# A change to a kernel

A Trainium2 kernel in raw Bass. Each change is traced through the code before it is run; then its result is given, and at the end why.

## The inputs

From the reference program:

~~~python
D_MODEL = 2048
BATCH = 1
SEQ = 256
DEPTH = 1
GRID_W = 64
MIX_WIDTH = D_MODEL
NA_WIDTH = D_MODEL // 4
NA_HEAD_DIM = 64
NA_HEADS = NA_WIDTH // NA_HEAD_DIM
NA_WIN_ROWS = 8
NA_WIN_COLS = 16
RW_WIDTH = 3 * D_MODEL // 8
RW_HEAD_DIM = 64
RW_HEADS = RW_WIDTH // RW_HEAD_DIM
DECAY_LORA = 64
ICLR_LORA = 64
GATE_LORA = 128
RET_WIDTH = MIX_WIDTH - NA_WIDTH - RW_WIDTH
RET_HEAD_DIM = 128
RET_HEADS = RET_WIDTH // RET_HEAD_DIM
RET_CHUNK = 128
NA_IN_COLS = 3 * NA_WIDTH
RW_IN_COLS = 3 * RW_WIDTH + 2 * DECAY_LORA + 2 * ICLR_LORA + GATE_LORA
RET_IN_COLS = 4 * RET_WIDTH
IN_COLS = NA_IN_COLS + RW_IN_COLS + RET_IN_COLS
D_FF = 4 * D_MODEL
NORM_EPS = 1e-6
LNX_EPS = 64e-5
kernel_name = 'hybrid_natten_rwkv7_retention_encoder'
_drawn_inputs = setup_inputs
def setup_inputs(seed: int = 0) -> dict:
    key = jax.random.key(seed)
    ks = jax.random.split(key, 24)
    f32 = jnp.float32
    def nrm(k, shape, scale):
        return jax.random.normal(k, shape, f32) * scale
    def gain(k, shape, base=1.0):
        return base + 0.05 * jax.random.normal(k, shape, f32)
    return {
        'x': nrm(ks[0], (BATCH, SEQ, D_MODEL), 1.0),
        'pre_mix_g': gain(ks[1], (DEPTH, D_MODEL)),
        'w_in': nrm(ks[2], (DEPTH, D_MODEL, IN_COLS), D_MODEL ** -0.5),
        'na_rpb': nrm(ks[3], (DEPTH, NA_HEADS, 2 * NA_WIN_ROWS - 1, 2 * NA_WIN_COLS - 1), 0.5),
        'rw_mu_prev': jax.random.uniform(ks[4], (DEPTH, RW_IN_COLS), f32, 0.0, 0.5),
        'rw_mu_next': jax.random.uniform(ks[5], (DEPTH, RW_IN_COLS), f32, 0.0, 0.5),
        'rw_w0': jax.random.uniform(ks[6], (DEPTH, 2, RW_WIDTH), f32, -4.0, 1.0),
        'rw_w2': nrm(ks[7], (DEPTH, 2, DECAY_LORA, RW_WIDTH), 0.5 * DECAY_LORA ** -0.5),
        'rw_a0': nrm(ks[8], (DEPTH, 2, RW_WIDTH), 0.5),
        'rw_a2': nrm(ks[9], (DEPTH, 2, ICLR_LORA, RW_WIDTH), 0.5 * ICLR_LORA ** -0.5),
        'rw_k_k': gain(ks[10], (DEPTH, RW_WIDTH), 0.85),
        'rw_k_a': gain(ks[11], (DEPTH, RW_WIDTH), 1.0),
        'rw_r_k': nrm(ks[12], (DEPTH, RW_HEADS, RW_HEAD_DIM), 0.1),
        'rw_g2': nrm(ks[13], (DEPTH, GATE_LORA, RW_WIDTH), GATE_LORA ** -0.5),
        'rw_lnx_g': gain(ks[14], (DEPTH, RW_WIDTH)),
        'rw_lnx_b': nrm(ks[15], (DEPTH, RW_WIDTH), 0.02),
        'w_out': nrm(ks[16], (DEPTH, MIX_WIDTH, D_MODEL), MIX_WIDTH ** -0.5),
        'post_mix_g': gain(ks[17], (DEPTH, D_MODEL)),
        'pre_mlp_g': gain(ks[18], (DEPTH, D_MODEL)),
        'w_up': nrm(ks[19], (DEPTH, D_MODEL, D_FF), D_MODEL ** -0.5),
        'w_down': nrm(ks[20], (DEPTH, D_FF, D_MODEL), D_FF ** -0.5),
        'post_mlp_g': gain(ks[21], (DEPTH, D_MODEL)),
    }
def setup_inputs(seed=0):
    import zlib
    import numpy as np
    out = dict(_drawn_inputs(seed))
    spreads = {}
    factors = {'rw_w2': 2.84, 'rw_k_k': 4.04, 'rw_lnx_b': 5.356}
    for name, (base, spread) in spreads.items():
        noise = np.random.default_rng([zlib.crc32(name.encode()), seed]).standard_normal(out[name].shape)
        drawn = base * np.exp(spread * noise) if base else spread * noise
        out[name] = __import__('jax').numpy.asarray(drawn.astype(out[name].dtype))
    for name, factor in factors.items():
        out[name] = (out[name] * factor).astype(out[name].dtype)
    return out
~~~

## The kernel

This version passes the check below. Parts that the changes do not touch are left out, as marked.

~~~python
from contextlib import ExitStack
import math
import numpy as np
import concourse.bass as bass
from concourse import mybir
ALU = mybir.AluOpType
ACT = mybir.ActivationFunctionType
F32 = mybir.dt.float32
F32R = mybir.dt.float32r
AX_X = mybir.AxisListType.X
P = 128
T = 256
TT = T // P
D = 2048
KT = D // P
NA_W, RW_W, RET_W = D // 4, 3 * D // 8, 3 * D // 8
NA_HEADS, NA_HD = NA_W // 64, 64
GRID_W, ROWS, WIN = 64, T // 64, 16
NA_T, RW_CT, RET_CT = 3 * NA_W // P, RW_W // P, RET_W // P
# ... lines 20 to 24 left out
FF_T = FF // P
# ... lines 26 to 30 left out
HALF = 1024
HALF_KT = KT // 2
RAW = 4
SPLIT = 3
U_RING = 4
OUT_H = 2 * W_IN_T
UP_H = OUT_H + 2 * KT
DOWN_H = UP_H + 2 * FF_T
# ... lines 39 to 98 left out
        dst, (lo, hi) = (c, CST[name]) if name in CST else (late, LATE[name])
# ... lines 100 to 140 left out
def layer(nc, x, pre_mix_g, w_in, na_rpb, rw_mu_prev, rw_mu_next, rw_w0, rw_w2, rw_a0, rw_a2, rw_k_k, rw_k_a,
          rw_r_k, rw_g2, rw_lnx_g, rw_lnx_b, w_out, post_mix_g, pre_mlp_g, w_up, w_down, post_mlp_g,
          cst_d, late_d, decay_d, out):
    with ExitStack() as ctx:
        def sb(name, shape, dt=F32):
            return ctx.enter_context(nc.sbuf_tensor(name, shape, dt))
        def sem(name):
            return ctx.enter_context(nc.semaphore(name))
        raw = sb("raw", [P, RAW, HALF])
        w_hi = sb("w_hi", [P, SPLIT, HALF], F32R)
        w_lo = sb("w_lo", [P, SPLIT, HALF], F32R)
        act_hi = sb("act_hi", [P, KT, T], F32R)
        act_lo = sb("act_lo", [P, KT, T], F32R)
# ... lines 154 to 156 left out
        small = sb("small", [P, 256])
        ARENA = 32896
        arena = sb("arena", [P, ARENA])
        psum = ctx.enter_context(nc.psum_tensor("psum", [P, 8, 512], F32))
        bank = [psum[:, b] for b in range(8)]
        scores = psum[:, 2:4].rearrange("p e (t k) -> p e t k", t=TT)
# ... lines 163 to 168 left out
        ident, ones = const("ident"), const("ones")
# ... lines 170 to 173 left out
        def cut(at, *shape):
            n = int(np.prod(shape))
            assert at + n <= ARENA, (at, n)
            v = arena[:, at:at + n]
            names = "abcd"[:len(shape)]
            if len(shape) == 1:
                return v
            return v.rearrange(f"p ({' '.join(names)}) -> p {' '.join(names)}",
                               **{k: s for k, s in zip(names[1:], shape[1:])})
# ... lines 183 to 214 left out
        x_n = cut(Q1, TT, D)
# ... lines 216 to 219 left out
        for q, at in enumerate((Q0, Q1)):
# ... lines 221 to 225 left out
            ec.append(small[:, 16 + 8 * q:24 + 8 * q].rearrange("p (d c) -> p d c", d=2))
# ... lines 227 to 264 left out
        y_f = cut(1536, RET_CT, T)
        silu_s = cut(0, RET_CT, T)
        o_all = cut(LATE_W, RET_CT, TT, P)
        y_na = cut(X2 + 1536, NA_T // 3, T)
        u = cut(0, FF_T, T)
        x1 = cut(16384, TT, D)
        gains = cut(20480, D)
        relu_t = cut(22528, 2, 512)
# ... lines 273 to 278 stand in the diff
            "eps_set", "ss_done", "sq_done", "rs_done", "xn_ready", "xt_done", "h_hi", "h_lo",
            "vec_t", "vec_ready", "coef_ready",
            "hi_half", "lo_half", "gemm_half", "bank_free", "pad_free", "zs_ready",
            "lora_done", "lora_free", "wd_ready", "quarter_done", "kk_sqd", "kk_summed", "kk_root", "kk_ready",
            "cum_ready", "exp_ready", "kb_ready", "bonus_in", "kd_scaled", "kd_ready", "kd_summed", "v_copied", "tilde_ready", "again_ready", "bm_done",
            "bkt_done", "vb_done", "bm_ready", "bkt_ready", "v_taken", "bonus_out", "query_ready", "zd_ready", "zt_ready", "zt_first", "p0_low", "p0_high",
            "p1_done", "v_part", "p1_ready", "q_done", "z_ready", "gy_done", "g_low", "g_high", "u_done", "u_low", "u_high",
            "s_done", "s_ready", "dec_ready", "y_done", "y_copied", "y_added",
            "ln_ms", "ln_root", "ln_ready", "gate_done", "gate_ready", "yt_done", "y_rw_ready",
# ... lines 288 to 294 stand in the diff
        block = ctx.enter_context(nc.Block())
        def link(eng, counter, name, ins):
            counter[0] += 1
            ins.then_inc(s[name], 1)
            eng.wait_ge(s[name], counter[0])
        def run(pieces):
            for piece in pieces:
                piece()
# ... lines 303 to 356 left out
        for i in range(RET_CT):
            assert due(KT * (RW_T + (NA_T + 2 * RET_CT + i) // 2 * 2 + 2) + DRAIN_LAG) < gap_of_mix(i), i
        bias_from = DONE[gap_of_turn(RW_CT - 1, 4)]
        BIAS_H = next(h for h in range(OUT_H) if HALF_KT * (h - SPLIT + 1) + LO_LAG >= bias_from) + RAW
        OUT_ORDER = list(range(NA_T // 3, NA_T // 3 + RW_CT)) + list(range(NA_T // 3)) + \
            list(range(NA_T // 3 + RW_CT, KT))
# ... lines 363 to 367 left out
        def _(sp):
            for t in range(TT):
                sp.dma_start(x_in[:, t], x[0, t * P:(t + 1) * P]).then_inc(s[("x_in", "x_in_next")[t]], 16)
            sp.dma_start(ident, cst_d[:, 0:P]).then_inc(s["ident_in"], 16)
# ... lines 372 to 375 left out
            def source(h):
                n, j = h // 2, h % 2
                if OUT_H <= h < UP_H:
                    return w_out_v[:, OUT_ORDER[n - OUT_H // 2], j * HALF:(j + 1) * HALF]
                if h >= DOWN_H:
                    return w_down_v[:, n - DOWN_H // 2, j * HALF:(j + 1) * HALF]
                view, col = (w_in_v, column_of_tile(n)) if h < OUT_H else (w_up_v, n - UP_H // 2)
                return view[:, j * HALF_KT:(j + 1) * HALF_KT, col * P:(col + 1) * P]
            def fetch(h):
                if h >= RAW:
                    sp.wait_ge(s["lo_half"], h - RAW + 1)
                src = source(h)
                dst = raw[:, h % RAW, :]
                if len(src.shape) == 3:
                    dst = dst.rearrange("p (k c) -> p k c", k=HALF_KT)
                sp.dma_start(dst, src).then_inc(raw_in[h % RAW], 16)
# ... lines 392 to 399 left out
            for i in range(ROWS):
                half = GRID_W * (i % 2)
                for r in range(ROWS):
                    src = bass.AP(tensor=na_rpb.tensor, offset=(r - i + 7) * 31 + WIN - 1 - (GRID_W - 1),
                                  ap=[[1, GRID_W], [15 * 31, NA_HEADS], [1, GRID_W]])
                    dst = bias[half:half + GRID_W, :, i // 2, r * GRID_W:(r + 1) * GRID_W]
                    sp.dma_start(dst, src).then_inc(s["bias_in"], 16)
            sp.dma_start(table, late_d).then_inc(s["table_in"], 16)
            sp.dma_start(decay.rearrange("p h x -> p (h x)"), decay_d).then_inc(s["decay_in"], 16)
            for h in range(BIAS_H, OUT_H + KT):
                fetch(h)
            sp.wait_ge(s["y_lo"], KT)
            sp.dma_start(x1, x[0].rearrange("(t p) d -> p t d", p=P)).then_inc(s["x_again"], 16)
            sp.dma_start(gains, post_mix_g.broadcast_to([P, D])).then_inc(s["gain_in"], 16)
            for h in range(OUT_H + KT, UP_H + KT):
                fetch(h)
            sp.wait_ge(s["x1_ready"], 2 * TT)
            sp.dma_start(gains, post_mlp_g.broadcast_to([P, D])).then_inc(s["gain_in"], 16)
            for h in range(UP_H + KT, END_H):
                fetch(h)
            for t in range(TT):
                for j in range(2):
                    cols = slice(j * HALF, (j + 1) * HALF)
                    sp.wait_ge(s["o_ready"], 2 * t + j + 1)
                    sp.dma_start(out[0, t * P:(t + 1) * P, cols], o_sb[:, t, cols]).then_inc(s["out_written"], 16)
            sp.wait_ge(s["out_written"], 16 * 2 * TT)
        @block.gpsimd
        def _(pool):
            for _ in range(2):
                pool.sem_inc(s["relu_free"], 1)
            pool.wait_ge(s["h_lo"], KT)
# ... lines 431 to 434 left out
            def tilde(t, p):
# ... lines 436 to 439 left out
                def first():
# ... lines 441 to 462 left out
                return [first, bonus_and_queries, lambda: key_rate(1), nothing, lambda: queries(1), nothing]
            def products(t, p, steps, early):
# ... lines 465 to 468 left out
                def first_inverse(d):
                    pool.wait_ge(s["bm_ready"], 4 * t + (2 * d + 2))
                    half = slice(d * NC, (d + 1) * NC)
                    if d == 0:
                        pool.wait_ge(s["query_ready"], 2 * t + 2)
                        for e in range(2):
                            h = slice(e * C, e * C + C)
                            last = pool.tensor_tensor(p1s[h, half], bms[p][h, e * NC:(e + 1) * NC, h],
                                                      off[h, 0].unsqueeze(1).broadcast_to([C, NC, C]), ALU.mult)
# ... lines 478 to 481 left out
                    pool.tensor_tensor(zt[:, half], p1s[:, half], eye.unsqueeze(1).broadcast_to([P, NC, C]),
# ... lines 483 to 504 left out
            pool.wait_ge(s["table_in"], 16)
            win = late_const("win").unsqueeze(1).broadcast_to([P, TT * ROWS, GRID_W])
            for h in range(NA_HEADS):
                b_h = bias[:, h].rearrange("p t (r c) -> p (t r) c", c=GRID_W)
                pool.tensor_tensor(b_h, b_h, win, ALU.add).then_inc(s["bias_ready"], 1)
            pool.wait_ge(s["y_added"], 2 * RW_CT)
            for i in range(RET_CT):
                drained(pool, NA_T + RET_CT + i)
# ... lines 513 to 522 stand in the diff
            def nxt(ins):
                link(dve, step, "dve_step", ins)
            dve.memset(eps, EPS).then_inc(s["eps_set"], 1)
            dve.memset(zpad[:, 0], 0.0).then_inc(s["pad_free"], 1)
            dve.memset(zpad[:, 1], 0.0).then_inc(s["pad_free"], 1)
            for t in range(TT):
                dve.wait_ge(s["sq_done"], t + 1)
                dve.reciprocal(small[:, 6 + t:7 + t], small[:, 4 + t:5 + t]).then_inc(s["rs_done"], 1)
                dve.wait_ge(s["rs_done"], t + 1)
                for j in range(2):
                    cols = slice(j * HALF, (j + 1) * HALF)
                    dve.tensor_scalar(x_n[:, t, cols], x_in[:, t, cols], small[:, 6 + t:7 + t], None, ALU.mult).then_inc(
                        s["xn_ready"], 1)
# ... lines 536 to 538 left out
            nxt(dve.tensor_scalar(small[:, 64:64 + RW_T], vect("mup"), -1.0, 1.0, ALU.mult, ALU.add))
            dve.tensor_tensor(small[:, 64:64 + RW_T], small[:, 64:64 + RW_T], vect("mun"), ALU.subtract).then_inc(
                s["coef_ready"], 1)
            dve.tensor_scalar(small[:, 32:32 + RW_CT], vect("ka"), -1.0, 1.0, ALU.mult, ALU.add)
            dve.tensor_scalar(small[:, 48:48 + RW_CT], vect("kk"), -1.0, None, ALU.mult).then_inc(s["coef_ready"], 1)
            def split_h(gain, blocks=range(KT)):
                for k in blocks:
                    dve.wait_ge(s["h_hi"], gain[1] + k + 1)
                    dve.scalar_tensor_tensor(act_lo[:, k], bank[2 + k % 6][:, 0:T], vect(gain[0])[:, k:k + 1],
                                             act_hi[:, k].bitcast(F32), ALU.mult, ALU.subtract).then_inc(s["h_lo"], 1)
            def lo(h):
                dve.wait_ge(s["hi_half"], h + 1)
                if h >= SPLIT:
                    dve.wait_ge(s["gemm_half"], h - SPLIT + 1)
                dve.tensor_tensor(w_lo[:, h % SPLIT], raw[:, h % RAW], w_hi[:, h % SPLIT].bitcast(F32),
                                  ALU.subtract).then_inc(s["lo_half"], 1)
            split_h(("g1", 0), range(10))
            lo(0)
            split_h(("g1", 0), range(10, KT))
# ... lines 558 to 571 left out
            at = {"gap": 0, "lo": 1, "shift": 0}
            def gap():
                done = DONE[at["gap"]]
                while at["shift"] < RW_GROUPS and KT * (group_tiles(at["shift"])[-1] + 1) + SHIFT_LAG <= done:
                    shift(at["shift"])
                    at["shift"] += 1
                while at["lo"] < OUT_H and HALF_KT * (at["lo"] - SPLIT + 1) + LO_LAG <= reached(at["gap"]):
                    lo(at["lo"])
                    at["lo"] += 1
                at["gap"] += 1
            def crossed(dst, src, name):
                half = slice(NC, 2 * NC)
                for e in range(2):
                    h, o = slice(e * C, e * C + C), slice((1 - e) * C, (2 - e) * C)
                    last = dve.transpose(dst[o, half].rearrange("p n t -> p (n t)"),
                                         src[h, half].rearrange("p n t -> p (n t)"))
                last.then_inc(s[name], 1)
            def transposed(dst, src, d, name):
                half = slice(d * NC, (d + 1) * NC)
                dve.transpose(dst[:, half].rearrange("p n t -> p (n t)"), src[:, half].rearrange("p n t -> p (n t)")).then_inc(
                    s[name], 1)
            def feed(t):
                def kk_norm():
# ... lines 595 to 599 left out
                    dve.scalar_tensor_tensor(kkn, zk[:, t], small[:, 48 + t:49 + t], kk_ss, ALU.mult,
                                             ALU.mult).then_inc(s["kk_ready"], 1)
                return [nothing] * 4 + [kk_norm]
            def tilde(t, p):
                r_i = zr[:, t]
                def sums(d):
# ... lines 606 to 614 left out
                    else:
                        dve.tensor_tensor(chunks(ce), chunks(cs)[:, :, C - 1:C].broadcast_to([P, NC, C]), chunks(cs),
# ... lines 617 to 630 left out
            def products(t, p, steps, early):
# ... lines 632 to 636 left out
                def mask_products(d):
                    dve.wait_ge(s["bm_done"], 2 * t + (d + 1))
                    for e in range(2):
                        dve.tensor_tensor(bms[p][:, (2 * d + e) * NC:(2 * d + e + 1) * NC],
                                          bank[4 + e].rearrange("p (c t) -> p c t", t=P),
                                          bm_mask[:, d, e].unsqueeze(1).broadcast_to([P, NC, P]),
                                          ALU.mult).then_inc(s["bm_ready"], 1)
                def first_inverse(d):
                    half = slice(d * NC, (d + 1) * NC)
                    if d:
                        dve.wait_ge(s["bm_ready"], 4 * t + 4)
                        for e in range(2):
                            h, o = slice(e * C, e * C + C), slice((1 - e) * C, (2 - e) * C)
                            last = dve.tensor_tensor(p1s[o, half], bms[p][h, (2 + e) * NC:(3 + e) * NC, h],
                                                     off[h, 0].unsqueeze(1).broadcast_to([C, NC, C]), ALU.mult)
# ... lines 652 to 714 left out
            def chunk(b, q, n):
# ... lines 716 to 739 left out
                def add_y():
# ... lines 741 to 745 left out
                    order = slice(NC - 1 - n, n + 1, 2 * n - NC + 1)
# ... lines 747 to 752 left out
            def norm_steps(tiles, count):
                cols = slice(tiles.start * NC, tiles.stop * NC)
                y = zk.rearrange("p i (c v) -> p (i c) v", v=C)[:, cols]
                mean, rstd = small[:, 96:96 + N][:, cols], small[:, 128:128 + N][:, cols]
                sq = ysq[:, cols]
# ... lines 758 to 761 left out
                def centre():
                    nxt(dve.tensor_scalar(mean, mean, -1.0 / C, None, ALU.mult))
                    nxt(dve.tensor_tensor(y, y, mean.unsqueeze(2).broadcast_to(wide), ALU.add))
# ... lines 765 to 771 left out
                def scale():
                    dve.wait_ge(s["ln_root"], count)
                    nxt(dve.reciprocal(rstd, rstd))
                    dve.tensor_tensor(y, y, rstd.unsqueeze(2).broadcast_to(wide), ALU.mult).then_inc(s["ln_ready"], 1)
                return [sums, centre, squares, variance, mean_square, scale]
            N = RW_CT * NC
            stage_a(gap, feed, tilde, products, level, chunk, STARTS, closing=norm_steps(slice(0, RW_CT - 1), 1))
            gap()
            run(norm_steps(slice(RW_CT - 1, RW_CT), 2))
# ... lines 781 to 794 left out
            def maxima(i):
                dve.wait_ge(s["sc_done"], i + 1)
                top = small[:, 160:164]
# ... lines 798 to 801 left out
            def rotate(i):
# ... lines 803 to 805 left out
                sin2 = late_const("sin").unsqueeze(1).broadcast_to([P, 2, T])
# ... lines 807 to 814 left out
            def decayed(i):
                dve.wait_ge(s["decay_in"], 16)
                dve.wait_ge(s["st_done"], i + 1)
                dve.wait_ge(s["ro_done"], i)
# ... lines 819 to 822 left out
            def turn(i):
# ... lines 824 to 828 left out
                if attend:
                    dve.wait_ge(s["p_ready"], 4 * i + 4)
                    dve.reciprocal(small[:, 168:172], small[:, 164:168]).then_inc(s["rinv_ready"], 1)
# ... lines 832 to 845 left out
            assert at["lo"] == OUT_H and at["gap"] == len(DONE) - 1
            step[0] = base + NA_T // 3
            def rest_of(n):
                k = OUT_ORDER[n]
                src = y_rw[:, n] if n < RW_CT else y_na[:, k] if k < NA_T // 3 else y_f[:, n - RW_CT - NA_T // 3]
                dve.wait_ge(s["y_hi"], n + 1)
                dve.tensor_tensor(act_lo[:, k], src, act_hi[:, k].bitcast(F32), ALU.subtract).then_inc(s["y_lo"], 1)
            for h in range(OUT_H, OUT_H + 2):
                lo(h)
            rest_of(0)
            ss = small[:, 176:176 + RET_CT * TT]
            dve.wait_ge(s["ro_ready"], 3 * RET_CT)
            dve.tensor_scalar(ss, ss, 1.0 / P, EPS, ALU.mult, ALU.add).then_inc(s["ret_ms"], 1)
            dve.wait_ge(s["silu_sig"], 1)
            dve.tensor_tensor(ret_g, ret_g, silu_s, ALU.mult).then_inc(s["silu_ready"], 1)
            dve.wait_ge(s["ret_root"], 1)
            dve.reciprocal(ss, ss).then_inc(s["ret_rs"], 1)
            dve.wait_ge(s["ret_rs"], 1)
            o_flat = o_all.rearrange("p h t v -> p (h t) v")
            dve.tensor_tensor(o_flat, o_flat, ss.unsqueeze(2).broadcast_to([P, RET_CT * TT, P]), ALU.mult).then_inc(
                s["on_ready"], 1)
            rest_of(1)
            dve.wait_ge(s["silu_ready"], 1)
            for n in range(RET_CT // 2):
                dve.wait_ge(s["ont_done"], n + 1)
                dve.tensor_tensor(y_f[:, 2 * n:2 * n + 2], bank[5 + n].rearrange("p (a t) -> p a t", a=2),
                                  ret_g[:, 2 * n:2 * n + 2], ALU.mult).then_inc(s["yf_ready"], 1)
            lo(OUT_H + 2)
            for n in range(2, KT):
                rest_of(n)
            for h in range(OUT_H + SPLIT, UP_H + 1):
                lo(h)
            def out_half(t, j):
                return psum[:, 4 * t + 2 * j:4 * t + 2 * j + 2].rearrange("p b n -> p (b n)")
# ... lines 880 to 905 stand in the diff
            for j in range(2):
                add_half(x1, 0, j, rs, "x1_ready")
# ... lines 908 to 918 stand in the diff
                dve.tensor_tensor(u_lo[:, m % U_RING], u[:, m], u_hi[:, m % U_RING].bitcast(F32),
                                  ALU.subtract).then_inc(s["ulo_done"], 1)
            lo(DOWN_H)
            u_rest(0)
            lo(DOWN_H + 1)
            for m in range(1, FF_T):
                u_rest(m)
                lo(DOWN_H + 2 * m)
                lo(DOWN_H + 2 * m + 1)
            dve.wait_ge(s["gain_in"], 32)
            for t in range(TT):
                rs = gained(1, t)
                for j in range(2):
                    add_half(o_sb, t, j, rs, "o_ready")
        @block.scalar
        def _(act):
            for name, v in (("g1", pre_mix_g), ("g2", pre_mlp_g), ("mup", rw_mu_prev), ("mun", rw_mu_next),
# ... lines 936 to 941 left out
            act.activation(small[:, 241:242], eps, ACT.Sqrt)
            for t in range(TT):
                act.wait_ge(s[("x_in", "x_in_next")[t]], 16)
                act.activation(x_n[:, t], x_in[:, t], ACT.Square, accum_out=small[:, t:t + 1]).then_inc(s["ss_done"], 1)
                act.wait_ge(s["ss_done"], t + 1)
                act.activation(small[:, 4 + t:5 + t], small[:, t:t + 1], ACT.Sqrt, bias=eps, scale=1.0 / D).then_inc(
                    s["sq_done"], 1)
            act.wait_ge(s["vec_ready"], 1)
            def split_h(gain, blocks=range(KT)):
                for k in blocks:
                    act.wait_ge(s["xt_done"], gain[1] + k + 1)
                    act.activation(act_hi[:, k], bank[2 + k % 6][:, 0:T], ACT.Copy,
                                   scale=vect(gain[0])[:, k:k + 1]).then_inc(s["h_hi"], 1)
            def hi(h):
                raw_landed(act, h)
                if h >= SPLIT:
                    act.wait_ge(s["gemm_half"], h - SPLIT + 1)
                act.activation(w_hi[:, h % SPLIT], raw[:, h % RAW], ACT.Copy).then_inc(s["hi_half"], 1)
            split_h(("g1", 0), range(10))
            hi(0)
            split_h(("g1", 0), range(10, KT))
            act.wait_ge(s["coef_ready"], 2)
            def to_zs(g):
# ... lines 965 to 968 left out
                act.activation(zpad[:, g % 2, 0:len(tiles), 1:T + 1], ps.rearrange("p (a t) -> p a t", t=T), ACT.Copy)
                for j, n in enumerate(tiles):
                    ct = RW_ORDER[n]
                    last = act.activation(z_of(ct), ps[:, j * T:(j + 1) * T], ACT.Copy, scale=small[:, 64 + ct:65 + ct])
                last.then_inc(s["bank_free"], 1)
            def to_nr(g):
# ... lines 975 to 988 left out
                act.activation(cut(nr_at(j), 2 * T), bank[6 + g % 2], ACT.Copy).then_inc(s["bank_free"], 1)
            at = {"gap": 0, "hi": 1, "drain": 0}
            def drain_until(depth):
                while at["drain"] < GROUPS and KT * (group_tiles(at["drain"])[-1] + 1) <= depth:
# ... lines 993 to 999 left out
            def gap():
                done = DONE[at["gap"]]
                drain_until(done - DRAIN_LAG)
                while at["hi"] < OUT_H and HALF_KT * (at["hi"] - SPLIT + 1) + HI_LAG <= reached(at["gap"]):
                    hi(at["hi"])
                    at["hi"] += 1
                at["gap"] += 1
            def feed(t):
# ... lines 1008 to 1018 left out
                def lora(d):
# ... lines 1020 to 1022 left out
                    for n, (dst, bias_name) in enumerate(((sig_w, "w0"), (rate, "a0"))):
                        act.activation(dst[:, d], bank[2][:, n * T:(n + 1) * T], ACT.Sigmoid,
# ... lines 1025 to 1034 left out
            def tilde(t, p):
                def decays(d):
                    if d == 0:
# ... lines 1038 to 1040 left out
                        for e in range(2):
                            act.activation(kd[:, e], rate[:, e], ACT.Identity, bias=small[:, 32 + t:33 + t],
# ... lines 1043 to 1050 left out
                def again(d):
                    act.wait_ge(s["tilde_ready"], 2 * t + (d + 1))
                    act.wait_ge(s["query_ready"], 2 * t + (d + 1))
                    for v in (ar[p][:, d], bk[:, d]):
                        last = act.activation(v[C:P, :, 2 * C:3 * C], v[C:P, :, 0:C], ACT.Copy)
                    last.then_inc(s["again_ready"], 1)
                return [lambda: decays(0), nothing, lambda: again(0), lambda: decays(1), nothing, lambda: again(1)]
            def products(t, p, steps, early):
# ... lines 1059 to 1072 left out
                for e in range(2):
                    act.activation(bkt[p][:, e], bank[4 + e].rearrange("p (n k) -> p n k", k=C), ACT.Copy).then_inc(
# ... lines 1075 to 1091 left out
            def chunk(b, q, n):
                gy = [bank[e][:, 0:2 * C].rearrange("p (d v) -> p d v", d=2) for e in range(2)]
                both = slice(n, 2 * NC - n, 2 * NC - 1 - 2 * n)
                def g():
                    act.wait_ge(s["gy_done"], 4 * b + (n + 1))
                    act.activation(gs[0:C], gy[0][0:C], ACT.Copy).then_inc(s["g_low"], 1)
                def u():
                    act.wait_ge(s["u_done"], 4 * b + (n + 1))
                    act.activation(uv[q][0:C, both, 0], bank[3][0:C, 0:2 * C].rearrange("p (d v) -> p d v", d=2),
                                   ACT.Copy).then_inc(s["u_low"], 1)
                def y():
# ... lines 1103 to 1106 left out
                    order = slice(n, NC - n, NC - 1 - 2 * n)
                    act.activation(y_i[0:C, order], gy[1][0:C], ACT.Copy)
                    act.activation(y_i[C:P, order], gy[0][C:P], ACT.Copy).then_inc(s["y_copied"], 1)
                return g, u, y
            rstd = small[:, 128:128 + RW_CT * NC]
            def root(tiles, count):
                act.wait_ge(s["ln_ms"], count)
                part = rstd[:, tiles.start * NC:tiles.stop * NC]
                act.activation(part, part, ACT.Sqrt).then_inc(s["ln_root"], 1)
            def take_gate(n):
                act.wait_ge(s["gate_done"], n + 1)
                act.activation(gate[:, 2 * n:2 * n + 2].rearrange("p a t -> p (a t)"), gate_bank[n], ACT.Copy).then_inc(
                    s["gate_ready"], 1)
            stage_a(gap, feed, tilde, products, level, chunk, STARTS,
                    closing=[nothing] * 5 + [lambda: root(slice(0, RW_CT - 1), 1)],
                    tail=[lambda n=n: take_gate(n) for n in range(3)])
            gap()
            root(slice(RW_CT - 1, RW_CT), 2)
            for t in range(TT):
                act.wait_ge(s["vna_done"], t + 1)
                act.wait_ge(s["y_added"], 2 * RW_CT)
                act.activation(v_na[:, t], bank[2 + t], ACT.Copy).then_inc(s["vna_ready"], 1)
            gap()
            def turn(i):
                attend = i < NA_T // 3
                if attend:
                    act.wait_ge(s["mx_ready"], i + 1)
                    for e in range(2):
                        for t in range(TT):
                            n = 2 * e + t
                            act.activation(sx[:, e, t], scores[:, e, t], ACT.Exp, bias=small[:, 160 + n:161 + n],
                                           accum_out=small[:, 164 + n:165 + n]).then_inc(s["p_ready"], 1)
                act.wait_ge(s["vt_done"], i + 1)
                act.wait_ge(s["ro_done"], i)
                act.activation(v_tok, bank[5][:, 0:T].rearrange("p (t v) -> p t v", t=TT), ACT.Copy).then_inc(
# ... lines 1142 to 1147 left out
                if attend:
                    act.wait_ge(s["rinv_ready"], i + 1)
                    act.wait_ge(s["o_done"], i + 1)
                    for e in range(2):
                        for t in range(TT):
                            n = 2 * e + t
                            act.activation(yq[:, t, e * C:(e + 1) * C], bank[1][:, (2 * t + e) * C:(2 * t + e + 1) * C],
                                           ACT.Copy, scale=small[:, 168 + n:169 + n]).then_inc(s["yq_ready"], 1)
                act.wait_ge(s["ro_done"], i + 1)
                act.wait_ge(s["ro_ready"], 3 * i)
                act.activation(o_all[:, i].rearrange("p t v -> p (t v)"), bank[5][:, T:2 * T],
                               ACT.Copy).then_inc(s["ro_ready"], 1)
                for t in range(TT):
                    act.activation(junk[:, t], bank[5][:, T + t * P:T + (t + 1) * P], ACT.Square,
                                   accum_out=small[:, 2 * i + 176 + t:2 * i + 177 + t]).then_inc(s["ro_ready"], 1)
                gap()
                if attend:
                    act.wait_ge(s["yqt_done"], i + 1)
                    act.activation(y_na[:, i], bank[1][:, T:2 * T], ACT.Copy).then_inc(s["y_na_ready"], 1)
# ... lines 1167 to 1170 left out
            assert at["hi"] == OUT_H and at["drain"] == GROUPS and at["gap"] == len(DONE) - 1
            def head_of(n):
                k = OUT_ORDER[n]
                if n < RW_CT:
                    act.wait_ge(s["y_rw_ready"], 1)
                    src = y_rw[:, n]
                elif k < NA_T // 3:
                    act.wait_ge(s["y_na_ready"], k + 1)
                    src = y_na[:, k]
                else:
                    h = n - RW_CT - NA_T // 3
                    act.wait_ge(s["yf_ready"], h // 2 + 1)
                    src = y_f[:, h]
                act.wait_ge(s["gemm_half"], OUT_H)
                act.activation(act_hi[:, k], src, ACT.Copy).then_inc(s["y_hi"], 1)
            for h in range(OUT_H, OUT_H + 2):
                hi(h)
# ... lines 1188 to 1190 left out
            ss = small[:, 176:176 + RET_CT * TT]
            act.wait_ge(s["ret_ms"], 1)
            act.activation(ss, ss, ACT.Sqrt).then_inc(s["ret_root"], 1)
            head_of(1)
            hi(OUT_H + 2)
            for n in range(2, KT):
                head_of(n)
            for h in range(OUT_H + SPLIT, UP_H + 1):
                hi(h)
            def half_squares(j, src, out, base, rs, count, sums_done, part_done, root_done):
                total = small[:, base + j:base + j + 1]
                act.activation(out, src, ACT.Square, accum_out=total).then_inc(s[sums_done], 1)
                act.wait_ge(s[sums_done], 2 * count + j + 1)
                if j == 0:
                    act.activation(rs, total, ACT.Identity, bias=eps, scale=1.0 / D).then_inc(s[part_done], 1)
                else:
                    act.wait_ge(s[part_done], count + 1)
                    act.activation(rs, total, ACT.Sqrt, bias=rs, scale=1.0 / D).then_inc(s[root_done], 1)
            def out_sums(stage, end):
                base = 192 + 16 * stage
                for t in range(TT):
                    for j in range(2):
                        if t == TT - 1 and j == 1:
                            act.wait_ge(s["gemm_half"], end)
                        else:
                            act.wait_ge(s["quarter_done"], 3 * stage + 2 * t + j + 1)
                        half_squares(j, psum[:, 4 * t + 2 * j:4 * t + 2 * j + 2].rearrange("p b n -> p (b n)"),
                                     square_out[:, 0, t, j], base + 2 * t, small[:, base + 8 + t:base + 9 + t],
                                     TT * stage + t, "yss_done", "ypart_done", "yroot_done")
            out_sums(0, UP_H)
            for t in range(TT):
                for j in range(2):
# ... lines 1223 to 1232 stand in the diff
                act.activation(relu_t[:, q % 2], bank[q % 2], ACT.Relu).then_inc(s["bank_free"], 1)
            for h in range(UP_H + SPLIT, DOWN_H):
                hi(h)
                if (h - UP_H - SPLIT + 1) % 4 == 0:
                    to_relu((h - UP_H - SPLIT + 1) // 4 - 1)
            def u_split(m):
                act.wait_ge(s["relu_free"], 3 + m // 2)
                act.wait_ge(s["gemm_half"], DOWN_H - 1 if m < U_RING else DOWN_H + 2 * (m - U_RING) + 2)
                act.activation(u_hi[:, m % U_RING], u[:, m], ACT.Copy).then_inc(s["uhi_done"], 1)
            hi(DOWN_H)
            u_split(0)
            hi(DOWN_H + 1)
            to_relu(UP_GROUPS - 1)
            for m in range(1, FF_T):
                u_split(m)
                hi(DOWN_H + 2 * m)
                hi(DOWN_H + 2 * m + 1)
# ... lines 1250 to 1259 stand in the diff
                for k in range(6):
                    turn_block(k, 1).then_inc(s["xt_done"], 1)
                for k in range(6, KT):
                    pe.wait_ge(s["h_lo"], first + k - 5)
                    turn_block(k, 0)
                    turn_block(k, 1).then_inc(s["xt_done"], 1)
# ... lines 1266 to 1272 stand in the diff
                if kt % HALF_KT == 0:
                    pe.wait_ge(s["lo_half"], h + 1)
                wh, wl = w_hi[:, h % SPLIT, at:at + P], w_lo[:, h % SPLIT, at:at + P]
                pe.matmul(dst, wh, act_hi[:, kt], start=kt == 0, stop=False)
                pe.matmul(dst, wh, act_lo[:, kt], start=False, stop=False)
                last = pe.matmul(dst, wl, act_hi[:, kt], start=False, stop=kt == KT - 1)
                if kt % HALF_KT == HALF_KT - 1:
                    last.then_inc(s["gemm_half"], 1)
            at_gap = [0]
            def gap():
                g = at_gap[0]
                for x in range(DONE[g], DONE[g + 1]):
                    n, kt = x // KT, x % KT
                    q = group_of_tile(n)
                    first = group_tiles(q)[0] == n
                    if n == 0:
                        pe.wait_ge(s["h_lo"], max(kt + 1, 11))
                    if kt == 0 and first and q >= 2:
                        pe.wait_ge(s["bank_free"], q - 1)
                    depth(bank[6 + q % 2][:, 0:T] if first else bank[6 + q % 2][:, T:2 * T], x // HALF_KT, kt)
                at_gap[0] += 1
            def feed(t):
                def lora(d):
                    h = slice(d * C, (d + 1) * C)
# ... lines 1297 to 1319 left out
            def products(t, p, steps, early):
                def key_products(d):
# ... lines 1322 to 1324 left out
                    for c in range(NC):
                        for e in range(2):
                            h = slice(e * C, e * C + C)
# ... lines 1328 to 1330 left out
                def bonus_and_v():
# ... lines 1332 to 1336 left out
                    for c in range(NC):
                        for e in range(2):
                            h, o = slice(e * C, e * C + C), slice((1 - e) * C, (2 - e) * C)
                            last = pe.matmul(bank[2][o, c * C:(c + 1) * C], vst[h, c * C:(c + 1) * C], ident[h, h],
# ... lines 1341 to 1354 left out
                for d in range(2):
                    for c in range(NC):
                        for e in range(2):
                            h = slice(e * C, e * C + C)
                            last = pe.transpose(bank[4 + e][:, (d * NC + c) * C:(d * NC + c + 1) * C],
                                                bk[h, d, c, e * C:e * C + P], ident[h, h])
# ... lines 1361 to 1371 left out
            def level(t, p, n, steps, between, behind):
                crossing = n < len(LEVELS) - 1
                def tiles():
                    for m in range(NC):
                        for d in range(2):
                            for e in range(2):
                                h, o = slice(e * C, e * C + C), slice((1 - e) * C, (2 - e) * C)
# ... lines 1379 to 1406 left out
            def chunk(b, q, n):
# ... lines 1408 to 1410 left out
                def v_part(m):
                    slot = (0, 1) if m < 2 else (1, 0)
                    for d in range(2):
                        c = (m, NC - 1 - m)[d]
                        for e in range(2):
                            h, o = slice(e * C, e * C + C), slice((1 - e) * C, (2 - e) * C)
# ... lines 1417 to 1480 left out
            def turn_y(tiles):
                for t in tiles:
                    for c in range(NC):
                        for e in range(2):
                            h, o = slice(e * C, e * C + C), slice((1 - e) * C, (2 - e) * C)
                            at = (t % 2) * T + c * C
                            last = pe.matmul(yt_bank[t // 2][h, at:at + C], zk[o, t, c * C:(c + 1) * C], ident[o, o],
# ... lines 1488 to 1502 left out
            for t in range(TT):
                for n in range(NA_W // P):
                    last = pe.transpose(bank[2 + t][:, n * P:(n + 1) * P], na_v(n)[:, t * P:(t + 1) * P], ident)
# ... lines 1506 to 1508 left out
            def attention_scores(i):
                pe.wait_ge(s["q_ready"], i + 1)
                for e in range(2):
                    h = slice(e * C, e * C + C)
# ... lines 1513 to 1518 left out
            def turn_p(i, e):
                pe.wait_ge(s["pt_ready"], 2 * i + e)
                pe.wait_ge(s["p_ready"], 4 * i + (2 * e + 2))
                for kt in range(TT):
                    for t in range(TT):
                        last = pe.transpose(bank[4][:, (2 * kt + t) * P:(2 * kt + t + 1) * P],
                                            sx[:, e, t, kt * P:(kt + 1) * P], ident)
                last.then_inc(s["pt_done"], 1)
            def turn(i):
# ... lines 1528 to 1531 left out
                for n, src in enumerate((ret_q(i), ret_k(i))):
                    last = pe.matmul(bank[0][:, n * T:(n + 1) * T], turn_pairs, src, start=True, stop=True)
                last.then_inc(s["rot_done"], 1)
                pe.wait_ge(s["v_tok_ready"], i)
                pe.wait_ge(s["ro_ready"], 3 * i)
                drained(pe, NA_T + 2 * RET_CT + i)
                for t in range(TT):
                    last = pe.transpose(bank[5][:, t * P:(t + 1) * P], ret_v(i)[:, t * P:(t + 1) * P], ident)
# ... lines 1540 to 1571 left out
                last.then_inc(s["ro_done"], 1)
                gap()
                if attend:
                    pe.wait_ge(s["yq_ready"], 4 * i + 4)
                    for t in range(TT):
                        last = pe.transpose(bank[1][:, T + t * P:T + (t + 1) * P], yq[:, t], ident)
# ... lines 1578 to 1583 left out
            def turn_o():
                pe.wait_ge(s["on_ready"], 1)
                pe.wait_ge(s["bank_free"], GROUPS)
                for n in range(RET_CT // 2):
                    for h in range(2):
                        for t in range(TT):
                            last = pe.transpose(bank[5 + n][:, h * T + t * P:h * T + (t + 1) * P], o_all[:, 2 * n + h, t],
                                                ident)
                    last.then_inc(s["ont_done"], 1)
            def rows(n, lhs_hi, lhs_lo, first=False, final=False):
                def part(t, j):
                    h = 2 * n + j
                    tokens = slice(t * P, (t + 1) * P)
                    for lhs, w, start, stop in ((lhs_hi, w_hi, first, False), (lhs_hi, w_lo, False, False),
                                                (lhs_lo, w_hi, False, final)):
                        for b in range(2):
                            last = pe.matmul(bank[4 * t + 2 * j + b], lhs[:, tokens],
                                             w[:, h % SPLIT, b * 512:(b + 1) * 512], start=start, stop=stop)
# ... lines 1602 to 1610 left out
                if first and n == OUT_H // 2:
# ... lines 1612 to 1615 left out
                    pe.wait_ge(s["yf_ready"], RET_CT // 2)
                    part(1, 0).then_inc(s["gemm_half"], 1)
                    part(1, 1).then_inc(s["gemm_half"], 1)
                    return
                for j in range(2):
                    if j:
                        pe.wait_ge(s["lo_half"], 2 * n + 2)
                    part(1, j)
                    if first and j == 0:
                        pe.wait_ge(s["bank_free"], GROUPS + UP_GROUPS)
                    part(0, j).then_inc(s["gemm_half"], 1)
# ... lines 1627 to 1637 stand in the diff
                    depth(bank[q % 2][:, (n % 2) * T:(n % 2 + 1) * T], UP_H + 2 * n + kt // HALF_KT, kt)
            for m in range(FF_T):
                pe.wait_ge(s["ulo_done"], m + 1)
                rows(DOWN_H // 2 + m, u_hi[:, m % U_RING], u_lo[:, m % U_RING], m == 0, m == FF_T - 1)
_INS = ("x", "pre_mix_g", "w_in", "na_rpb", "rw_mu_prev", "rw_mu_next", "rw_w0", "rw_w2", "rw_a0", "rw_a2", "rw_k_k",
        "rw_k_a", "rw_r_k", "rw_g2", "rw_lnx_g", "rw_lnx_b", "w_out", "post_mix_g", "pre_mlp_g", "w_up", "w_down",
        "post_mlp_g")
def kernel(**inputs):
# ... lines 1646 to 1656 left out
~~~

## The check

Each version is built for the chip and then run in the instruction-level simulator with its race detector on. The run must end, and the outputs must be finite and agree with the reference within bounds. A version can fail by a data race, a semaphore race, a deadlock, NaN or inf, wrong values, a read of memory that it has not written, or a refusal by the build. The simulator fills memory that was never written with NaN and refuses most reads of bytes that still belong to an earlier tile.

## Change 1, to the kernel above

~~~diff
--- before.py
+++ after.py
@@ -273,6 +273,7 @@
         o_sb = cut(0, TT, D)
         y_sb = cut(0, TT, D)
         square_out = cut(8192, 2, TT, 2, HALF)
+        token_scale = cut(23552, T)
         eps = small[:, 240:241]
         s = {n: sem(n) for n in (
             "x_in", "x_in_next", "ident_in", "consts_in", "vec_in", "lora_in", "g2_in", "bias_in", "table_in", "decay_in", "gain_in", "x_again", "out_written",
@@ -288,7 +289,7 @@
             "bias_ready", "vna_done", "vna_ready", "q_ready", "sc_done", "mx_ready", "p_ready", "rinv_ready",
             "pt_done", "pt_ready", "o_done", "yq_ready", "yqt_done", "y_na_ready",
             "silu_sig", "silu_ready", "rot_in", "rot_done", "qk_ready", "vt_done", "v_tok_ready", "st_done", "st_ready",
-            "ro_done", "ro_ready", "ret_ms", "ret_root", "ret_rs", "on_ready", "ont_done", "yf_ready", "y_hi", "y_lo", "yss_done", "ypart_done", "yroot_done", "yrs_done", "x1_ready", "hss_done", "hpart_done", "hroot_done", "hrs_done",
+            "ro_done", "ro_ready", "ret_ms", "ret_root", "ret_rs", "on_ready", "ont_done", "yf_ready", "y_hi", "y_lo", "yss_done", "ypart_done", "yroot_done", "yrs_done", "x1_ready", "hss_done", "hpart_done", "hroot_done", "hrs_done", "y_gained", "scale_done", "scale_ready", "relu_scaled",
             "relu_free", "uhi_done", "ulo_done", "o_ready",
             "dve_step")}
         raw_in = [sem(f"raw_in{r}") for r in range(RAW)]
@@ -513,10 +514,21 @@
                 pool.wait_ge(s["qk_ready"], 2 * i)
                 for n, src in enumerate((ret_q(i), ret_k(i))):
                     pool.tensor_tensor(qk_cos[:, n], src, late_const("cos"), ALU.mult).then_inc(s["rot_in"], 1)
+            def out_gain(stage):
+                pool.wait_ge(s["yss_done"], 2 * TT * stage + TT + 1)
+                pool.wait_ge(s["gain_in"], 16 * (stage + 1))
+                pool.tensor_tensor(y_sb[:, 1, 0:HALF], psum[:, 4:6].rearrange("p b n -> p (b n)"), gains[:, 0:HALF],
+                                   ALU.mult).then_inc(s["y_gained"], 1)
+            out_gain(0)
+            pool.wait_ge(s["scale_ready"], 1)
             for q in range(UP_GROUPS):
                 pool.wait_ge(s["bank_free"], GROUPS + q + 1)
-                dst = u[:, 2 * q:2 * q + 2].rearrange("p a t -> p (a t)")
-                pool.tensor_tensor(dst, relu_t[:, q % 2], relu_t[:, q % 2], ALU.mult).then_inc(s["relu_free"], 1)
+                r = relu_t[:, q % 2].rearrange("p (a t) -> p a t", a=2)
+                pool.tensor_tensor(r, r, token_scale.unsqueeze(1).broadcast_to([P, 2, T]), ALU.mult).then_inc(
+                    s["relu_scaled"], 1)
+                pool.wait_ge(s["relu_scaled"], q + 1)
+                pool.tensor_tensor(u[:, 2 * q:2 * q + 2], r, r, ALU.mult).then_inc(s["relu_free"], 1)
+            out_gain(1)
         @block.vector
         def _(dve):
             step = [0]
@@ -880,26 +892,25 @@
             def gained(stage, t):
                 rs = small[:, 200 + 16 * stage + t:201 + 16 * stage + t]
                 count = TT * stage + t + 1
-                dve.wait_ge(s["yss_done"], 2 * count - 1)
-                dve.tensor_tensor(y_sb[:, t, 0:HALF], out_half(t, 0), gains[:, 0:HALF], ALU.mult)
+                if t == 0:
+                    dve.wait_ge(s["yss_done"], 2 * count - 1)
+                    dve.tensor_tensor(y_sb[:, t, 0:HALF], out_half(t, 0), gains[:, 0:HALF], ALU.mult)
                 dve.wait_ge(s["yss_done"], 2 * count)
                 nxt(dve.tensor_tensor(y_sb[:, t, HALF:D], out_half(t, 1), gains[:, HALF:D], ALU.mult))
                 dve.wait_ge(s["yroot_done"], count)
                 dve.reciprocal(rs, rs).then_inc(s["yrs_done"], 1)
                 dve.wait_ge(s["yrs_done"], count)
+                if t:
+                    dve.wait_ge(s["y_gained"], stage + 1)
                 return rs
             def add_half(dst, t, j, rs, name):
                 cols = slice(j * HALF, (j + 1) * HALF)
                 dve.scalar_tensor_tensor(dst[:, t, cols], y_sb[:, t, cols], rs, x1[:, t, cols], ALU.mult,
                                          ALU.add).then_inc(s[name], 1)
-            def scale_h(t):
+            def token_root(t):
                 rs = small[:, 232 + t:233 + t]
                 dve.wait_ge(s["hroot_done"], t + 1)
                 dve.reciprocal(rs, rs).then_inc(s["hrs_done"], 1)
-                dve.wait_ge(s["hrs_done"], t + 1)
-                for j in range(2):
-                    cols = slice(j * HALF, (j + 1) * HALF)
-                    dve.tensor_scalar(y_sb[:, t, cols], x1[:, t, cols], rs, None, ALU.mult).then_inc(s["xn_ready"], 1)
             dve.wait_ge(s["x_again"], 16)
             dve.wait_ge(s["gain_in"], 16)
             rs = gained(0, 0)
@@ -908,11 +919,12 @@
             rs = gained(0, 1)
             for j in range(2):
                 add_half(x1, 1, j, rs, "x1_ready")
-            dve.wait_ge(s["x1_ready"], 2 * TT)
+            lo(UP_H + 1)
+            split_h(("g2", KT))
+            lo(UP_H + 2)
             for t in range(TT):
-                scale_h(t)
-            split_h(("g2", KT))
-            for h in range(UP_H + 1, DOWN_H):
+                token_root(t)
+            for h in range(UP_H + SPLIT, DOWN_H):
                 lo(h)
             def u_rest(m):
                 dve.wait_ge(s["uhi_done"], m + 1)
@@ -1223,10 +1235,12 @@
                     act.wait_ge(s["x1_ready"], 2 * t + j + 1)
                     half_squares(j, x1[:, t, j * HALF:(j + 1) * HALF], square_out[:, 1, t, j], 224 + 2 * t,
                                  small[:, 232 + t:233 + t], t, "hss_done", "hpart_done", "hroot_done")
-                    if t == 1 and j == 0:
-                        hi(UP_H + 1)
-            hi(UP_H + 2)
-            split_h(("g2", KT))
+                if t == 0:
+                    hi(UP_H + 1)
+                    hi(UP_H + 2)
+                    split_h(("g2", KT))
+            act.wait_ge(s["scale_done"], 1)
+            act.activation(token_scale, bank[7][:, 0:T], ACT.Copy).then_inc(s["scale_ready"], 1)
             def to_relu(q):
                 act.wait_ge(s["gemm_half"], UP_H + 4 * (q + 1))
                 act.wait_ge(s["relu_free"], q + 1)
@@ -1250,10 +1264,10 @@
             out_sums(1, END_H)
         @block.tensor
         def _(pe):
-            def turned(src, first):
+            def turned(src, first, ready, least=0):
                 def turn_block(k, t):
                     if k in (0, KT // 2):
-                        pe.wait_ge(s["xn_ready"], 2 * TT * (first // KT) + 2 * t + 1 + k // (KT // 2))
+                        pe.wait_ge(s[ready], max(2 * t + 1 + k // (KT // 2), least))
                     return pe.transpose(bank[2 + k % 6][:, t * P:(t + 1) * P], src[:, t, k * P:(k + 1) * P], ident)
                 for k in range(6):
                     turn_block(k, 0)
@@ -1266,7 +1280,7 @@
             pe.wait_ge(s["ident_in"], 16)
             pe.wait_ge(s["vec_in"], 16 * len(VEC))
             pe.transpose(bank[1][:, 0:VEC_N], vstage[0:VEC_N, :], ident[0:VEC_N, 0:VEC_N]).then_inc(s["vec_t"], 1)
-            turned(x_n, 0)
+            turned(x_n, 0, "xn_ready")
             pe.wait_ge(s["vec_ready"], 1)
             def depth(dst, h, kt):
                 at = (kt % HALF_KT) * P
@@ -1627,11 +1641,17 @@
             for n in range(KT):
                 pe.wait_ge(s["y_lo"], n + 1)
                 rows(OUT_H // 2 + n, act_hi[:, OUT_ORDER[n]], act_lo[:, OUT_ORDER[n]], n == 0, n == KT - 1)
-            turned(y_sb, KT)
+            turned(x1, KT, "x1_ready", 2 * TT - 1)
             for n in range(FF_T):
                 q = n // 2
                 if n % 2 == 0 and q >= 2:
                     pe.wait_ge(s["bank_free"], GROUPS + q - 1)
+                if n == 2:
+                    pe.wait_ge(s["hrs_done"], TT)
+                    for t in range(TT):
+                        last = pe.matmul(bank[7][:, t * P:(t + 1) * P], small[:, 232 + t:233 + t].broadcast_to([P, P]),
+                                         ident, start=True, stop=True)
+                    last.then_inc(s["scale_done"], 1)
                 for kt in range(KT):
                     if n == 0:
                         pe.wait_ge(s["h_lo"], KT + kt + 1)
~~~

### Trace

1. The hunks, in order.
   - `token_scale = cut(23552, T)`: a new arena view of 256 floats.
   - Semaphore list: adds `y_gained`, `scale_done`, `scale_ready`, `relu_scaled`.
   - gpsimd: `out_gain(0)` and `out_gain(1)` touch `psum[:, 4:6]`, `gains` and `y_sb[:, 1, 0:HALF]`. The square of relu becomes a scale by `token_scale`, then a square.
   - vector: `gained` skips the first half for `t` = 1 and waits on `y_gained`. `scale_h` becomes `token_root`. `lo` and `split_h` are reordered.
   - scalar: `hi(UP_H + 1)`, `hi(UP_H + 2)` and `split_h` move into `t == 0`. A wait on `scale_done` and a copy of bank 7 to `token_scale` are added.
   - tensor, `turned`: takes a semaphore name and a floor; the first call passes `"xn_ready"`.
   - tensor, second phase: `turned(x1, KT, "x1_ready", 3)`, and at `n == 2` two matmuls into bank 7.

2. Arena. `relu_t` is 2 × 512 at 22528 and ends at 23552. `token_scale` covers 23552..23808, under 32896. `gains` is 20480..22528 and `x1` 16384..20480, so neither late view overlaps it. Earlier tenants of that range are in left-out lines. Its writer, the ACT copy, follows the whole output projection, and its reader waits on `scale_ready`, so the first read has a writer.

3. `out_gain` operands. The call is `pool.tensor_tensor(y_sb[:, 1, 0:HALF], psum[:, 4:6].rearrange("p b n -> p (b n)"), gains[:, 0:HALF], ALU.mult)`. `psum` comes from `nc.psum_tensor("psum", [P, 8, 512], F32)`, so the first input is banks 4 and 5 of PSUM, [128, 1024]. The engine is gpsimd, because the function is defined under `@block.gpsimd`. Is the operand legal there? The Trainium skill's PSUM page gives GpSimd neither read nor write access and says that any GpSimd op with a PSUM operand fails the compiler back end's verifier with "GPSIMD Instructions cannot access PSUM". The call is unconditional: `out_gain(0)` and `out_gain(1)` are both emitted. The build therefore has an instruction to refuse.

4. Counts of `out_gain`. For stage 0 it waits `yss_done` 2·2·0 + 2 + 1 = 3, the sum of `t` = 1, `j` = 0. For stage 1 it waits 7, the same point one stage later. `gain_in` 16 and 32 match the two gain DMAs. DVE waits `y_gained` at `stage + 1` before `add_half` for `t` = 1, and `x1_ready` 3 follows that. The ordering is sound apart from the operand's legality.

5. Transposes from `x1`. Does PE overwrite banks still being read? `turn_block(0, 0)` waits max(1, 3) = 3 on `x1_ready`. Value 3 is posted after `gained(0, 1)`, which has waited for `y_gained` and for DVE's own read of banks 6 and 7 through `nxt`. Blocks `k` = 8 wait 3 for `t` = 0 and 4 for `t` = 1, which is when the second half of token tile 1 exists. This closes.

6. Relu scaling. `relu_scaled` rises once per `q`, and Pool waits `q + 1` before squaring the same bytes. ACT refills slot `q % 2` after `relu_free` reaches `q + 1`, where the two initial increments leave the refill of `q` = 2 waiting for the square of `q` = 0. Scaling after the relu by a positive reciprocal root gives the same product as scaling before it. This closes.

7. Token scale matmul. The stationary operand is the column `small[:, 232 + t]` broadcast to [P, P], the moving operand is `ident`. Output column n on every row is rs[n], the wanted row vector. Bank 7 was last used by `turned` at `k` = 5 and 11, and by `n` = 2 the waits on `h_lo` at `n` = 0 cover all 16 blocks. Up-projection groups use banks 0 and 1. Values and bank are in order.

8. Order of the token scale against the weights. Can ACT reach its wait before PE can signal it?
   - ACT, after the squares, runs `act.wait_ge(s["scale_done"], 1)`. Until then it has issued `hi` up to `UP_H + 2`; `hi(UP_H + 3)` is first issued by `for h in range(UP_H + SPLIT, DOWN_H)`, later in program order.
   - PE signals `scale_done` at `n == 2`, after the `kt` loops of `n` = 0 and `n` = 1.
   - `n` = 0 uses halves `UP_H` and `UP_H + 1`. `n` = 1 uses `UP_H + 2` for `kt` 0..7, and `UP_H + 2·1 + 1` = `UP_H + 3` for `kt` 8..15.
   - At `kt` = 8, `depth` runs `pe.wait_ge(s["lo_half"], h + 1)`, which is `UP_H + 4`.
   - DVE's `lo(UP_H + 3)` waits `hi_half` at `UP_H + 4`, which only `hi(UP_H + 3)` on ACT can give.
   
   So ACT waits for PE, PE for DVE and DVE for ACT. This is a certain cycle on every schedule, if the kernel gets as far as running.

9. The earlier part of that chain. `split_h` inside ACT's `t == 0` waits for `xt_done`, which needs `x1_ready` 4. DVE posts it from `yroot_done` 2, already issued by `out_sums(0, UP_H)`. DVE's `lo(UP_H + 1)` needs `hi(UP_H + 1)`, issued just before. `token_root` needs `hroot_done`, which ACT gives after `split_h` without waiting on DVE beyond `h_hi`/`x1_ready`. No earlier stall arises.

10. `out_gain(1)` destination. `y_sb[:, 1, 0:HALF]` is arena 2048..3072, where `u` tiles 8 to 11 lay. Stage-1 sums follow the last down-projection matmul, which waited `ulo_done` for every tile, so those reads are finished. This closes.

11. Weighing. There are two certain faults: the gpsimd read of PSUM banks 4 and 5 (step 3), and the three-engine wait cycle around `scale_done` (step 8). The build comes before the run, and the PSUM operand is rejected there, so it should be met first. The cycle is the second candidate, if the build let the operand through. The forecast is a refusal by the build.

Verdict before the run: the build refuses it (chance of passing: 1 in 100).

### Result

The version was refused by the build.

~~~text
ValueError: I-1174 (InstTensorTensor): ins[0], tensor 'psum', is in PSUM, which the Pool engine (nc.gpsimd) cannot read or write, and the compiler refuses it. Issue this instruction on nc.vector or nc.scalar, or give it a tensor in SBUF
  line 1674, in kernel: layer(nc, *args)
  line 427, in layer: @block.gpsimd
  line 522, in _: out_gain(0)
  line 520, in out_gain: pool.tensor_tensor(y_sb[:, 1, 0:HALF], psum[:, 4:6].rearrange("p b n -> p (b n)"), gains[:, 0:HALF],
~~~

## Trying a fix

Step 3 found it: the message's `ins[0]`, `psum`, is the PSUM half that `out_gain(0)` reads on Pool, at lines 520 and 522. Pool needs an SBUF copy made by ACT. Step 8's `scale_done` cycle, still hidden, needs ACT's wait moved behind `hi(UP_H + 3)`.

~~~diff
--- before.py
+++ after.py
@@ -516,7 +516,7 @@
                     pool.tensor_tensor(qk_cos[:, n], src, late_const("cos"), ALU.mult).then_inc(s["rot_in"], 1)
             def out_gain(stage):
-                pool.wait_ge(s["yss_done"], 2 * TT * stage + TT + 1)
+                pool.wait_ge(s["y_gained"], 2 * stage + 1)
                 pool.wait_ge(s["gain_in"], 16 * (stage + 1))
-                pool.tensor_tensor(y_sb[:, 1, 0:HALF], psum[:, 4:6].rearrange("p b n -> p (b n)"), gains[:, 0:HALF],
+                pool.tensor_tensor(y_sb[:, 1, 0:HALF], y_sb[:, 1, 0:HALF], gains[:, 0:HALF],
                                    ALU.mult).then_inc(s["y_gained"], 1)
             out_gain(0)
@@ -902,5 +902,5 @@
                 dve.wait_ge(s["yrs_done"], count)
                 if t:
-                    dve.wait_ge(s["y_gained"], stage + 1)
+                    dve.wait_ge(s["y_gained"], 2 * stage + 2)
                 return rs
             def add_half(dst, t, j, rs, name):
@@ -1230,4 +1230,7 @@
                                      square_out[:, 0, t, j], base + 2 * t, small[:, base + 8 + t:base + 9 + t],
                                      TT * stage + t, "yss_done", "ypart_done", "yroot_done")
+                        if t == 1 and j == 0:
+                            act.activation(y_sb[:, 1, 0:HALF], psum[:, 4:6].rearrange("p b n -> p (b n)"),
+                                           ACT.Copy).then_inc(s["y_gained"], 1)
             out_sums(0, UP_H)
             for t in range(TT):
@@ -1240,7 +1243,8 @@
                     hi(UP_H + 2)
                     split_h(("g2", KT))
-            act.wait_ge(s["scale_done"], 1)
-            act.activation(token_scale, bank[7][:, 0:T], ACT.Copy).then_inc(s["scale_ready"], 1)
             def to_relu(q):
+                if q == 0:
+                    act.wait_ge(s["scale_done"], 1)
+                    act.activation(token_scale, bank[7][:, 0:T], ACT.Copy).then_inc(s["scale_ready"], 1)
                 act.wait_ge(s["gemm_half"], UP_H + 4 * (q + 1))
                 act.wait_ge(s["relu_free"], q + 1)
~~~

Pool now touches only SBUF, and `y_gained` runs ACT 1, Pool 2, then 3 and 4 in stage 1. By `to_relu(0)` ACT has issued `hi(UP_H + 6)`, so PE can reach `scale_done`, and Pool has `scale_ready` before `to_relu(2)` needs a freed slot. The risks are the semaphore shared by two engines, the broadcast stationary operand and earlier tenants of `token_scale` in left-out lines. A pass is likely. Chance of passing: 80 in 100.

The patched version passed the check.

The run confirms that the two edits together build and pass; neither was tested alone, and the patched version was not run on a chip. The patch cures both faults. Pool keeps the multiply by `gains`, in both stages, but it now waits for a copy by ACT, so Pool's direct use of the sums is given up and ACT gets one more instruction per stage. The scaling by `token_scale` stays.

## Why change 1 failed

The operand's memory decides, not its order: the Trainium skill's PSUM page gives GpSimd no access to PSUM. Before the change, `gained` ran both products on VectorE, which may read it.

A second rule decides the cycle: an in-order engine must not wait for a signal that depends on an instruction later in its own queue. Formerly ACT's `split_h` there waited only on `xt_done`, which needs no later half.

On a chip. The build refuses this version, so no program exists and nothing reaches a chip.

The trace in hindsight. The forecast was right. Step 3 decided it, from operand space and engine.

Step 9 is false where it says "`hroot_done`, which ACT gives after `split_h`": `hroot_done` 1 is posted in the `t` = 0 pass, before `split_h`; only 2 follows it. The same step also names `h_hi` among ACT's waits on DVE: ACT posts `h_hi`, and what its `split_h` depends on from DVE, besides `x1_ready`, is `h_lo`, through PE's `pe.wait_ge(s["h_lo"], first + k - 5)`.

Step 10 is false where it says "Stage-1 sums follow the last down-projection matmul": only `t` = 1, `j` = 1 waits `gemm_half` at `END_H`; the other three wait `quarter_done`, whose increments are left out. So its closing partly rested on unseen lines.

Step 8's cycle was never run, because the build stopped first. It follows from the printed lines, and the patched version breaks it by moving ACT's wait into `to_relu(0)`. The pass agrees with that but does not prove it, since no run had the cycle alone.

To carry over. When a change moves an instruction to gpsimd, check the memory space of every operand, since an input or output in PSUM makes the build refuse it whatever the waits say.
